# A change to a kernel

A Trainium2 kernel in raw Bass. Each change is traced through the code before it is run; then its result is given, and at the end why.

## The inputs

From the reference program:

~~~python
D_MODEL = 1024
BATCH = 1
SEQ = 1024
DEPTH = 1
DEC_BATCH = 1
DEC_SEQ = 32
PAST_LEN = 512
CHUNK = 64
D_LRU = 1024
N_LRU_BLOCKS = 8
LRU_BLOCK = D_LRU // N_LRU_BLOCKS
CONV_WIDTH = 4
LRU_C = 8.0
N_RET_HEADS = 8
RET_QK_DIM = 128
RET_V_DIM = 128
D_RET_QK = N_RET_HEADS * RET_QK_DIM
D_RET_V = N_RET_HEADS * RET_V_DIM
ROPE_BASE = 10000.0
N_GROUPS = 4
EXPERTS_PER_GROUP = 8
N_EXPERTS = N_GROUPS * EXPERTS_PER_GROUP
TOP_K = 2
D_EXPERT = 512
MOE_BLOCK = 128
EPS = 1e-6
IN_WIDTHS = (D_LRU, D_LRU, D_RET_QK, D_RET_QK, D_RET_V, D_RET_V, D_MODEL, D_MODEL)
D_IN = sum(IN_WIDTHS)
kernel_name = "hybrid_rglru_retention_hmoe_stream_step"
~~~

The reference program's inputs, by name, type and shape:

~~~text
x_prompt: float32 [1, 1024, 1024]
x_sample: float32 [1, 32, 1024]
cache_conv: float32 [1, 1, 3, 1024]
state_lru: float32 [1, 1, 1024]
state_ret: float32 [1, 1, 8, 128, 128]
norm_mix_g: float32 [1, 1024]
w_in: float32 [1, 1024, 8192]
conv_w: float32 [1, 4, 1024]
conv_b: float32 [1, 1024]
lru_wa: float32 [1, 8, 128, 128]
lru_ba: float32 [1, 1024]
lru_wx: float32 [1, 8, 128, 128]
lru_bx: float32 [1, 1024]
lru_lambda: float32 [1, 1024]
ret_gn_g: float32 [1, 1024]
w_lru_o: float32 [1, 1024, 1024]
w_ret_o: float32 [1, 1024, 1024]
w_out: float32 [1, 1024, 1024]
norm_ffn_g: float32 [1, 1024]
w_router_group: float32 [1, 1024, 4]
b_router_group: float32 [1, 4]
w_router_expert: float32 [1, 1024, 32]
b_router_expert: float32 [1, 32]
w_exp_gate: float32 [1, 32, 1024, 512]
w_exp_up: float32 [1, 32, 1024, 512]
w_exp_down: float32 [1, 32, 512, 1024]
norm_final_g: float32 [1024]
~~~

## The kernel

This version passes the check below. Parts that the changes do not touch are left out, as marked.

~~~python
from contextlib import ExitStack
import numpy as np
import concourse.bass as bass
from concourse import mybir
F32 = mybir.dt.float32
F32R = mybir.dt.float32r
U32 = mybir.dt.uint32
I32 = mybir.dt.int32
ALU = mybir.AluOpType
ACT = mybir.ActivationFunctionType
AX = mybir.AxisListType
ds = bass.ds
P = 128
D = 1024
KD = D // P
SEQ = 1024
DEC = 32
PAST = 512
T = SEQ + DEC
NT = SEQ // P
NTILE = NT + 1
# ... lines 22 to 31 left out
PER_GROUP = 8
E = GROUPS * PER_GROUP
FE = 512
KF = FE // P
CHUNK_W = 4 * FE
SLOTS = 96
# ... lines 38 to 73 left out
    scale = float(P) ** -0.5
# ... lines 75 to 100 left out
    def __init__(self, eng, sem, base=0):
        self.eng, self.sem, self.base, self.n = eng, sem, base, 0
# ... lines 103 to 113 left out
        sb = lambda n, s, d=F32: ctx.enter_context(nc.sbuf_tensor(n, s, d))
        sem = lambda n: R.spend(ctx.enter_context(nc.semaphore(f"job_{n}")))
# ... lines 116 to 119 left out
        self.w_hi = [sb(f"w_hi{s}", [P, KD, P], F32R) for s in range(2)]
# ... lines 121 to 124 left out
        self.raw_in = [sem(f"raw_in{s}") for s in range(2)]
        self.hi_done = [sem(f"hi_done{s}") for s in range(2)]
# ... lines 127 to 133 left out
        self.M, self.before = M, before
# ... lines 135 to 148 left out
    def column(self, pe, s, turn, c, x_hi, x_lo, before_k=lambda k: None):
# ... lines 150 to 161 left out
    def product(self, pe, s, turn, x_hi, x_lo, after=lambda c: None):
# ... lines 163 to 180 left out
        sb = lambda n, s, d=F32: ctx.enter_context(nc.sbuf_tensor(f"nm_{n}", s, d))
        sem = lambda n: R.spend(keep.enter_context(nc.semaphore(f"nm_{n}")))
        x = R.u.rearrange("p (c k t) -> p c k t", c=CT, k=KD)
        sq = [sb(f"square{b}", [P, KD, CW]) for b in range(2)]
        rms = [sb(f"rms{b}", [P, CW]) for b in range(2)]
        ones = sb("ones", [P, 4 * P])
        warm = sb("warm", [P, 2])
# ... lines 188 to 192 left out
        sq_done, summed = sem("sq_done"), sem("summed")
        rms_done, xn_done = sem("rms_done"), sem("xn_done")
        hi_done, lo_done = sem("hi_done"), sem("lo_done")
# ... lines 196 to 246 left out
        def square(c):
            if c == 2:
                act.wait_ge(summed, 1)
            for m, ks in enumerate(PARTS[c]):
                act.wait_ge(x_in[c][m], 16)
                act.activation(sq[c % 2][:, ks, :], x[:, c, ks, :], ACT.Square).then_inc(sq_done, 1)
        def root(c):
            act.wait_ge(summed, c + 1)
            if c == 2:
                act.wait_ge(xn_done, 2)
            act.activation(rms[c % 2][:], total[c % 2][:, 0:CW], ACT.Sqrt, bias=R.eps[:], scale=1.0 / D).then_inc(rms_done, 1)
        def hi(c):
            for m, ks in enumerate(HALVES):
                act.wait_ge(xn_done, 2 * c + m + 1)
                act.activation(M.xn_hi[:, ks, cols(c)], x[:, c, ks, :], ACT.Copy).then_inc(hi_done, 1)
# ... lines 262 to 287 left out
        st = Steps(dve, dve_step)
# ... lines 289 to 302 left out
        st.link(dve.scalar_tensor_tensor(out=sp_s[:], in0=sp_a[:], scalar=2.0, in1=sp_s[:],
                                         op0=ALU.mult, op1=ALU.add))
# ... lines 305 to 331 left out
        sb = lambda n, s, d=F32: ctx.enter_context(nc.sbuf_tensor(n, s, d))
        sem = lambda n: R.spend(keep.enter_context(nc.semaphore(f"lru_{n}")))
        psum = M.psum
        pg = [ctx.enter_context(nc.psum_tensor(f"lru_pg{g}", [P, 512], F32)) for g in range(2)]
# ... lines 336 to 342 left out
        mu = sb("mult", [P, XC])
# ... lines 344 to 362 left out
        LAST = KD - 1
# ... lines 364 to 513 left out
def merge(nc, keep, A, R, J, tag, gate_col, w_out_name, src, dst, following, before, pe_between=lambda pe, c, k: None,
          entry=None):
    M = J.M
    with ExitStack() as ctx:
        sb = lambda n, s, d=F32: ctx.enter_context(nc.sbuf_tensor(f"{tag}_{n}", s, d))
        sem = lambda n: R.spend(keep.enter_context(nc.semaphore(f"{tag}_{n}")))
# ... lines 520 to 627 left out
class Turns:
    ORDER = (("sc", 1), ("sc", 2), ("o", 0), ("o", 1), ("o", 2), ("vt", 0), ("vt", 1), ("vt", 2), ("ot", 0), ("kt", 0),
             ("ot", 1), ("kt", 1), ("ot", 2), ("kt", 2), ("kv", 0), ("kv", 1), ("kv", 2), ("sc", 0))
    FIRST = ORDER[5:8] + ORDER[9:14:2] + ORDER[14:]
    LAST = ORDER[0:5] + ORDER[8:13:2]
    def __init__(self, nc, ctx, keep, R):
        self.passed = R.passed
        self.bank = [ctx.enter_context(nc.psum_tensor(f"ret_turn{b}", [P, 4, P], F32)) for b in range(2)]
        self.free = [R.spend(keep.enter_context(nc.semaphore(f"ret_turn_free{b}"))) for b in range(2)]
        self.done = {s: R.spend(keep.enter_context(nc.semaphore(f"ret_{s}_done"))) for s in ("sc", "o", "vt", "ot", "kt", "kv")}
# ... lines 638 to 642 left out
        used = lambda some: sum(in_loop[p] == bank for p in some)
        mine = places[kind]
        before = sum(bank_of[p] == bank for p in mine[:mine.index((stage, c))])
# ... lines 646 to 650 left out
        b, before = self.at(kind, h, stage, c)
# ... lines 652 to 659 left out
        b, before = self.at(kind, h, stage, c)
# ... lines 661 to 663 left out
def retention(nc, keep, A, R, J, out_prompt, out_sample, following, earlier):
    M = J.M
    with ExitStack() as ctx:
        sb = lambda n, s, d=F32: ctx.enter_context(nc.sbuf_tensor(f"ret_{n}", s, d))
        sem = lambda n: R.spend(keep.enter_context(nc.semaphore(f"ret_{n}")))
# ... lines 669 to 681 left out
        on = sb("out_tokens", [P, NTILE, P])
# ... lines 683 to 700 left out
        STATE_STEPS = NT + 1
# ... lines 702 to 704 left out
        rows = lambda t: P if t < NT else DEC
# ... lines 706 to 845 left out
        def take(s, turn, dst, func, after=lambda c: None):
# ... lines 847 to 918 left out
        def gated(kind, step, head, before=lambda c: None):
# ... lines 920 to 1019 left out
class Router:
    def __init__(self, nc, ctx, R, H):
        sb = lambda n, s, d=F32: ctx.enter_context(nc.sbuf_tensor(f"rt_{n}", s, d))
        sem = lambda n: ctx.enter_context(nc.semaphore(f"rt_{n}"))
# ... lines 1024 to 1028 left out
        self.sample_rows_done = sem("sample_rows_done")
# ... lines 1030 to 1043 left out
        before = sb("before", [P, NTILE + 1, E])
# ... lines 1045 to 1054 left out
        bank = ctx.enter_context(nc.psum_tensor("rt_bank", [P, 512], F32))
# ... lines 1056 to 1059 left out
        g_in = sem("g_in")
# ... lines 1061 to 1070 left out
        def iota(n, ts):
            return R.const[:, CN_IOTA:CN_IOTA + n].unsqueeze(1).broadcast_to((P, ts.stop - ts.start, n))
# ... lines 1073 to 1079 stand in the diff
            self.hw = [sl(f"hot_w{k}", [P, NTILE, E]) for k in range(2)]
        def choose(dve, ts):
# ... lines 1082 to 1157 left out
        def weigh_slots(dve):
            for k in range(2):
                dve.tensor_tensor(self.hw[k][:], hot[k][:], wide(w[k], E), ALU.mult).then_inc(hw_done, 1)
        def weigh_over_rows(dve, k):
            st = self.steps
# ... lines 1163 to 1190 stand in the diff
        self.sample_rows = sample_rows
        def stage_out(act):
            act.wait_ge(st_turned, 1)
            act.activation(H.small[:], pst, ACT.Copy).then_inc(self.st_out, 1)
        self.stage_out = stage_out
        def scalar(act):
            act.wait_ge(g_in, 2)
# ... lines 1198 to 1246 left out
        self.vector, self.scalar, self.tensor = vector, scalar, tensor
        self.choose_early = lambda dve: choose(dve, EARLY)
# ... lines 1249 to 1255 stand in the diff
        sem = lambda n: keep.enter_context(nc.semaphore(f"op_{n}"))
        ps = lambda n, s: ctx.enter_context(nc.psum_tensor(f"op_{n}", s, F32))
        XR = H.XR
        w_raw = [R.u[:, k * D:(k + 1) * D] for k in range(KD)]
        w_hi = sb("w_hi", [P, KD, D], F32R)
        w_lo = sb("w_lo", [P, KD, D], F32R)
# ... lines 1262 to 1268 left out
        ss, rms, rstd = (sb(n, [P, NTILE]) for n in ("sum_sq", "rms", "rstd"))
# ... lines 1270 to 1278 left out
        out_done = [sem(f"out_done{n}") for n in range(2)]
        h_done = [sem(f"h_done{n}") for n in range(2)]
        h_stored, xf_stored = H.h_stored, H.xf_stored
        sq_done, rms_done = sem("sq_done"), sem("rms_done")
        rstd_done = sem("rstd_done")
        xf_done, gained = sem("xf_done"), sem("gained")
# ... lines 1285 to 1289 left out
        N2 = D // 512
        rows = lambda t: P if t < NT else DEC
        span = lambda t: slice(t * P, t * P + rows(t))
# ... lines 1293 to 1326 left out
        for name, at, n in (("w_router_group", 0, GROUPS), ("w_router_expert", GROUPS, E)):
# ... lines 1328 to 1341 left out
        def project(t, half, between=lambda: None):
# ... lines 1343 to 1495 left out
    p.projected = lambda eng: eng.wait_ge(out_done[1], NTILE)
    p.logits_out = lambda eng: eng.wait_ge(logit_out, NTILE)
    return p
class Chunks:
    FIRST = 8
    RAW = 15
# ... lines 1502 to 1508 stand in the diff
    sp.dma_start(H.raw[b][0], A["w_chunks"][Chunks.ID[e], c]).then_inc(H.raw_in[b], 16)
def experts(nc, keep, A, R, H, router, earlier, xf_rows, h_rows, outs):
    with ExitStack() as ctx:
        sb = lambda n, s, d=F32: ctx.enter_context(nc.sbuf_tensor(f"ex_{n}", s, d))
        sem = lambda n: keep.enter_context(nc.semaphore(f"ex_{n}"))
        ps = lambda n, s: ctx.enter_context(nc.psum_tensor(f"ex_{n}", s, F32))
        SPLIT, RAW, AT, N_CHUNKS = Chunks.SPLIT, Chunks.RAW, Chunks.AT, len(Chunks.ORDER)
        y_prompt, y_sample, conv_p, lru_p, conv_s, lru_s = outs
        w_hi = [sb(f"w_hi{c}", [P, CHUNK_W], F32R) for c in range(SPLIT)]
        H.raw += [view_twice(nc, ctx, f"ex_raw{c}", CHUNK_W) for c in range(Chunks.FIRST, RAW)]
        raw, w_lo = [x for x, _ in H.raw], [x for _, x in H.raw]
        XE, ROWS = 2, Routed.ROWS
        xe = [sb(f"rows{b}", [P, D]) for b in range(XE)]
        row = H.row
        x_hi, x_lo = sb("x_hi", [P, KD, SLOTS], F32R), sb("x_lo", [P, KD, SLOTS], F32R)
        sil, hid = sb("silu", [P, FE]), sb("hidden", [P, FE])
        h_hi, h_lo = sb("h_hi", [P, KF, SLOTS], F32R), sb("h_lo", [P, KF, SLOTS], F32R)
        y = [sb(f"y_rows{b}", [P, D]) for b in range(2)]
        pg, pu, ph = ps("gate", [P, FE]), ps("up", [P, FE]), ps("h_turned", [P, KF, P])
# ... lines 1528 to 1534 stand in the diff
        h_turned, h_hi_done, h_lo_done = sem("h_turned"), sem("h_hi_done"), sem("h_lo_done")
        y_done, y_added = sem("y_done"), sem("y_added")
# ... lines 1537 to 1543 stand in the diff
        router.late(ctx, py[1], g_fin[0:1, :].rearrange("p (a b) -> p a b", a=E))
        osem = lambda n: keep.enter_context(nc.semaphore(f"ov_{n}"))
        ov_wg = R.u[:, 0:KD * FE].rearrange("p (k n) -> p k n", k=KD)
        ov_wu = R.u[:, KD * FE:2 * KD * FE].rearrange("p (k n) -> p k n", k=KD)
        ov_wd = H.more[:, 0:KF * D].rearrange("p (k n) -> p k n", k=KF)
        ov_xt, ov_y = xe[0], y[0]
        ov_x_t = xe[1][:].rearrange("p (k n) -> p k n", k=KD)
        ov_hid_t = y[1][:, 0:KF * P].rearrange("p (k n) -> p k n", k=KF)
# ... lines 1552 to 1555 left out
        ov_h_turned, ov_h_out, ov_y_done = osem("h_turned"), osem("h_out"), osem("y_done")
        ov_w_copied, ov_weighed, ov_added, ov_put = osem("w_copied"), osem("weighed"), osem("added"), osem("put")
# ... lines 1558 to 1582 stand in the diff
            n_over = eng.value_load(H.over[0:1, E:E + 1], min_val=0, max_val=E)
            with eng.If(n_over > 0):
# ... lines 1585 to 1598 left out
    def sync(sp):
# ... lines 1600 to 1615 left out
        def each(i):
            e = listed(sp, i)
            sp.wait_ge(ov_weighed, i * (2 * NTILE) + 2)
            for dst, name in ((ov_wg, "w_exp_gate"), (ov_wu, "w_exp_up"), (ov_wd, "w_exp_down")):
                src = A[name][0, ds(e, 1)].rearrange("o (k p) n -> p (o k) n", p=P)
                sp.dma_start(dst, src).then_inc(ov_w_in, 16)
            def body(t, g, n):
                sp.wait_ge(ov_x_turned, g * 2)
# ... lines 1624 to 1639 stand in the diff
                sp.dma_start(al[t][0:n_rows(t), :], h_rows[span(t), :]).then_inc(al_in, 16)
            sp.wait_ge(al_done, NTILE)
            for t in LAST_FIRST:
                sp.dma_start(out_rows(t), al[t][0:n_rows(t), :]).then_inc(al_stored, 16)
            sp.wait_ge(al_stored, 16 * NTILE)
        start_at_one(sp, (ov_x_in, 16))
        sp.wait_ge(used, N_CHUNKS)
# ... lines 1647 to 1653 stand in the diff
            if e >= ROWS:
                pool.wait_ge(y_added, 16 * (e - ROWS + 1))
            pool.tensor_copy(row[e % ROWS][:], H.slots[:, Chunks.ID[e]:Chunks.ID[e] + 1]).then_inc(row_set, 1)
        def load(e):
            b = e % XE
            if e >= XE:
                pool.wait_ge(x_turned, 2 * (e - XE) + 2)
# ... lines 1661 to 1691 left out
        for s in range(E + 1):
            if s + 2 < E:
                load(s + 2)
            if 0 < s <= ADDED:
                store(s - 1)
        def indirect(out, out_at, in_, in_at, bound):
            return pool.indirect_dma_start(
                out=out, out_offset=out_at and bass.IndirectOffsetOnAxis(ap=out_at[:], axis=0),
# ... lines 1700 to 1720 stand in the diff
                pool.wait_ge(ov_added, g * 16)
                pool.sem_inc(ov_put, 1)
# ... lines 1723 to 1735 stand in the diff
            pe.matmul(out, a_hi, b_lo, start=False, stop=False)
            return pe.matmul(out, a_lo, b_hi, start=False, stop=last)
        def turn_x(e):
            b = e % XE
            pe.wait_ge(xe_in[b], 16 * (e // XE) + 16)
# ... lines 1741 to 1745 left out
        def up_or_gate(e, out, cs):
            for i, c in enumerate(cs):
                n = AT[e, c]
                pe.wait_ge(lo_done, n + 1)
                hi = w_hi[n % SPLIT][:].rearrange("p (k n) -> p k n", k=4)
                lo = w_lo[n % RAW].rearrange("p (k n) -> p k n", k=4)
                for k in range(4):
                    kk = 4 * i + k
                    ins = three(out[0:SLOTS, :], x_hi[:, kk, :], x_lo[:, kk, :], hi[:, k, :], lo[:, k, :],
                                kk == 0, kk == KD - 1)
                ins.then_inc(used, 1)
        def turn_h(e):
            pe.wait_ge(hid_done, e + 1)
            pe.wait_ge(h_lo_done, e)
# ... lines 1760 to 1769 stand in the diff
                lo = w_lo[n % RAW].rearrange("p (k n) -> p k n", k=2)
                for k in range(2):
                    kk = 2 * i + k
                    for m in range(N2):
                        at = slice(m * 512, m * 512 + 512)
                        ins = three(py[m][0:SLOTS, :], h_hi[:, kk, :], h_lo[:, kk, :], hi[:, k, at], lo[:, k, at],
                                    kk == 0, kk == KF - 1)
# ... lines 1777 to 1782 stand in the diff
                    n = AT[e, c]
                    pe.wait_ge(lo_done, n + 1)
                    hi = w_hi[n % SPLIT][:].rearrange("p (k n) -> p k n", k=2)
# ... lines 1786 to 1792 stand in the diff
        router.tensor(pe)
        turn_x(0)
        for s in range(E + 1):
            if s < E:
# ... lines 1797 to 1803 stand in the diff
                up_or_gate(s, pu, (2, 3))
            if s + 1 < E:
# ... lines 1806 to 1813 stand in the diff
            wait_alone(pe, ov_w_in, i * 48 + 48, R.passed)
            def body(t, g, n):
# ... lines 1816 to 1829 left out
                for k in range(KF):
                    ins = pe.transpose(ph[:, k, 0:n], hid[0:n, k * P:(k + 1) * P], R.ident[0:n, 0:n])
# ... lines 1832 to 1834 left out
                for m in range(N2):
                    for k in range(KF):
                        ins = pe.matmul(py[m][0:n, :], ov_hid_t[:, k, 0:n], ov_wd[:, k, m * 512:m * 512 + 512],
# ... lines 1838 to 1845 stand in the diff
        def hi(e, c):
            n = AT[e, c]
            act.wait_ge(H.raw_in[n % RAW], 16 * (n // RAW) + 16)
            if n >= SPLIT:
                act.wait_ge(used, n - SPLIT + 1)
            act.activation(w_hi[n % SPLIT][:], raw[n % RAW], ACT.Copy).then_inc(hi_done, 1)
        def x_part(e):
            for m in range(2):
                act.wait_ge(x_turned, 2 * e + m + 1)
# ... lines 1855 to 1861 stand in the diff
            act.activation(sil[0:SLOTS, :], pg[0:SLOTS, :], ACT.Silu).then_inc(silu_done, 1)
        def out_half(e, m, src):
            act.activation(y[e % 2][0:SLOTS, m * 512:m * 512 + 512], src[0:SLOTS, :], ACT.Copy,
                           scale=weight(e)).then_inc(y_done, 1)
        def out(e):
            act.wait_ge(used, AT[e, 5] + 1)
            if e == 0:
                router.scalar_weights(act)
            if e >= 2:
                act.wait_ge(y_added, 16 * (e - 1))
            for m in range(N2):
                out_half(e, m, py[m])
        act.wait_ge(R.cleared, 1)
        router.stage_out(act)
        earlier.projected(act)
        for c in range(3):
# ... lines 1878 to 1886 stand in the diff
            silu(s)
# ... lines 1888 to 1918 stand in the diff
                for m in range(2):
                    act.wait_ge(ov_x_turned, g * 2 + m + 1)
                    act.activation(ov_x_t[:, 4 * m:4 * m + 4, 0:n], px[m][:, :, 0:n], ACT.Copy).then_inc(ov_x_out, 1)
                act.wait_ge(ov_gu_done, g * 2 + 1)
                act.wait_ge(ov_hid_done, g)
                act.activation(sil[0:n, :], pg[0:n, :], ACT.Silu).then_inc(ov_silu_done, 1)
                act.wait_ge(ov_h_turned, g + 1)
                act.wait_ge(ov_y_done, g * 2)
                act.activation(ov_hid_t[:, :, 0:n], ph[:, :, 0:n], ACT.Copy).then_inc(ov_h_out, 1)
            over_tiles(act, i, body)
        start_at_one(act, (ov_x_out, 2), (ov_silu_done, 1), (ov_h_out, 1))
        over_experts(act, each, behind=behind)
# ... lines 1931 to 1937 stand in the diff
            for m in range(2):
                dve.wait_ge(x_hi_done, 2 * e + m + 1)
                dve.tensor_tensor(x_lo[:, 4 * m:4 * m + 4, :], px[m][:, :, 0:SLOTS],
# ... lines 1941 to 1947 stand in the diff
            dve.wait_ge(h_turned, e)
            dve.tensor_tensor(hid[0:SLOTS, :], sil[0:SLOTS, :], pu[0:SLOTS, :], ALU.mult).then_inc(hid_done, 1)
        dve.wait_ge(R.cleared, 1)
        earlier.logits_out(dve)
        router.vector(dve)
# ... lines 1953 to 1958 left out
        for s in range(E):
            lo(s, 3)
            if s:
                h_part(s - 1)
                lo(s - 1, 4)
                lo(s - 1, 5)
            hidden(s)
            if s + 1 < E:
                lo(s + 1, 0)
# ... lines 1968 to 2020 stand in the diff
                dve.wait_ge(ov_h_turned, g)
                dve.tensor_tensor(hid[0:n, :], sil[0:n, :], pu[0:n, :], ALU.mult).then_inc(ov_hid_done, 1)
# ... lines 2023 to 2035 left out
def view_twice(nc, ctx, name, width):
    with ExitStack() as plain:
        x = plain.enter_context(nc.sbuf_tensor(name, [P, width], F32))
    return x[:], ctx.enter_context(nc.sbuf_tensor(f"{name}_lo", [P, width], F32R))[:]
class Resident:
    def __init__(self, nc, ctx):
        sb = lambda n, s, d=F32: ctx.enter_context(nc.sbuf_tensor(n, s, d))
# ... lines 2043 to 2049 left out
        self.eps = sb("eps", [P, 1])
# ... lines 2051 to 2058 left out
    ROWS = 4
    def __init__(self, nc, ctx, R):
        sb = lambda n, s, d=F32: ctx.enter_context(nc.sbuf_tensor(f"h_{n}", s, d))
        self.more, more_lo = view_twice(nc, ctx, "raw_more", 4 * CHUNK_W)
        self.raw = [tuple(x[:, c * CHUNK_W:(c + 1) * CHUNK_W] for x in pair)
                    for pair in ((R.u, R.u_lo), (self.more, more_lo)) for c in range(4)]
        self.raw_in = [ctx.enter_context(nc.semaphore(f"raw_in{c}")) for c in range(Chunks.RAW)]
# ... lines 2066 to 2071 left out
        self.bias = sb("bias", [P, ROUT])
        self.slots = sb("slots", [SLOTS, E], U32)
        self.w_slot = sb("w_slot", [SLOTS, E])
        self.row = [sb(f"row{b}", [SLOTS, 1], U32) for b in range(self.ROWS)]
# ... lines 2076 to 2078 left out
def trunk_kernel(nc, A, outs):
    y_prompt, y_sample, conv_p, lru_p, ret_p, conv_s, lru_s, ret_s = outs
    merged_lru = nc.dram_tensor("merged_lru", (KD, P, T), F32).ap()
    merged = nc.dram_tensor("merged", (KD, P, T), F32).ap()
    h_rows = nc.dram_tensor("h_rows", (T, D), F32).ap()
    xf_rows = nc.dram_tensor("xf_rows", (T, D), F32).ap()
    with ExitStack() as ctx:
        R = Resident(nc, ctx)
# ... lines 2087 to 2122 left out
        H = Routed(nc, ctx, R)
        router = Router(nc, ctx, R, H)
# ... lines 2125 to 2153 left out
def kernel(**inputs):
# ... lines 2155 to 2158 left out
    arrays, A = {}, {}
# ... lines 2160 to 2166 left out
    for name, a in [(n, inputs[n]) for n in _INS] + [("w_chunks", chunks), ("par_columns", par), ("x_columns", columns),
# ... lines 2168 to 2170 left out
        A[name] = nc.dram_tensor(f"in_{name}", a.shape, mybir.dt.from_np(a.dtype), kind="ExternalInput").ap()
    outs = [nc.dram_tensor(f"out_{i}", shape, F32, kind="ExternalOutput").ap() for i, shape in enumerate(_OUTS)]
# ... lines 2173 to 2175 left out
~~~

## The check

Each version is built for the chip and then run in the instruction-level simulator with its race detector on. The run must end, and the outputs must be finite and agree with the reference within bounds. A version can fail by a data race, a semaphore race, a deadlock, NaN or inf, wrong values, a read of memory that it has not written, or a refusal by the build. The simulator fills memory that was never written with NaN and refuses most reads of bytes that still belong to an earlier tile. The race detector takes semaphore waits and drains, with what follows from them, as order. Queue order serves between TensorE's matmuls and transposes, except in the row-tile case below; on another engine it does not order a compute instruction's write after an earlier compute instruction's read, whatever the distance. It also counts as data races, when nothing orders them, two engines on one PSUM bank and 32-partition quadrant, reads included; two matmuls from different row tiles of one tiling mode into one bank and quadrant; and two Pool instructions in which different Q7 cores both read or both write the same 16 partitions, the cores being counted from each operand's start partition. A wait on an engine's compute instruction covers its earlier compute instructions. Most reads of SBUF or PSUM bytes last written under another tensor's name are refused, padding included.

## Change 1, to the kernel above

~~~diff
--- before.py
+++ after.py
@@ -1073,7 +1073,7 @@
         st = Steps(None, step)
         def late(ctx, slot_bank, scratch):
             self.pm = slot_bank[0:SLOTS, 0:E]
-            self.sample_row = [ctx.enter_context(nc.sbuf_tensor(f"rt_sample_row{k}", [SLOTS, 1], U32)) for k in range(2)]
+            self.sample_row = [ctx.enter_context(nc.sbuf_tensor(f"rt_sample_row{k}", [SLOTS, 1], U32)) for k in range(len(Chunks.IN_SLOTS))]
             self.no_row = ctx.enter_context(nc.sbuf_tensor("rt_no_row", [SLOTS, 1], U32))
             self.over_x = scratch
             sl = lambda n, sh: ctx.enter_context(nc.sbuf_tensor(f"rt_{n}", sh, F32))
@@ -1163,28 +1163,36 @@
             st.link(dve.tensor_scalar(fits[k][:], rank[k][:], float(SLOTS), None, ALU.is_ge))
             dve.wait_ge(hw_done, 2)
             st.link(dve.tensor_tensor(self.hw[k][:], self.hw[k][:], wide(fits[k], E), ALU.mult))
-        def weigh_over(dve):
+        def weigh_over_sum(dve):
             st = self.steps
             st.link(dve.tensor_tensor(H.w_over[:], self.hw[0][:], self.hw[1][:], ALU.add))
             st.link(dve.memset(ones[:], 1.0))
+        def weigh_over_scan(dve):
+            st = self.steps
             st.link(dve.tensor_tensor_scan(out=over_n[:], data0=ones[:], data1=over[:], initial=0.0,
                                            op0=ALU.mult, op1=ALU.add))
             st.link(dve.tensor_copy(over_f[:, E:E + 1], over_n[:, E - 1:E]))
             st.link(dve.tensor_tensor(over_n[:], over_n[:], over[:], ALU.mult))
             st.link(dve.tensor_scalar(ones[:], R.const[0:1, CN_IOTA:CN_IOTA + E], 1.0, None, ALU.add))
+        def weigh_over_place(dve):
+            st = self.steps
             st.link(dve.tensor_tensor(self.over_x, over_n[:].unsqueeze(1).broadcast_to((1, E, E)),
                                       ones[:].unsqueeze(2).broadcast_to((1, E, E)), ALU.is_equal))
+        def weigh_over_index(dve):
+            st = self.steps
             st.link(dve.tensor_tensor(self.over_x, self.over_x,
                                       R.const[0:1, CN_IOTA:CN_IOTA + E].unsqueeze(1).broadcast_to((1, E, E)),
                                       ALU.mult))
+        def weigh_over_list(dve):
+            st = self.steps
             st.link(dve.tensor_reduce(over_f[:, 0:E], self.over_x, AX.X, ALU.add))
             dve.tensor_copy(H.over[:], over_f[:]).then_inc(self.over_set, 1)
-        def sample_rows(dve, last_two):
+        def sample_rows(dve, in_slots):
             st = self.steps
             st.link(dve.tensor_scalar(slot_none[:], slot_f[:], float(SEQ), NOWHERE, ALU.is_lt, ALU.mult))
             st.link(dve.scalar_tensor_tensor(out=slot_none[:], in0=slot_f[:], scalar=-float(SEQ), in1=slot_none[:],
                                              op0=ALU.add, op1=ALU.add))
-            for k, e in enumerate(last_two):
+            for k, e in enumerate(in_slots):
                 dve.tensor_copy(self.sample_row[k][:], slot_none[:, e:e + 1]).then_inc(self.sample_rows_done, 1)
             st.link(dve.memset(slot_none[:, 0:1], NOWHERE))
             dve.tensor_copy(self.no_row[:], slot_none[:, 0:1]).then_inc(self.sample_rows_done, 1)
@@ -1249,7 +1257,9 @@
         self.place_early = lambda dve: place(dve, EARLY)
         self.rank_early, self.late = rank_early, late
         self.scalar_weights, self.tensor_weights = scalar_weights, tensor_weights
-        self.weigh_slots, self.weigh_over_rows, self.weigh_over = weigh_slots, weigh_over_rows, weigh_over
+        self.weigh_slots, self.weigh_over_rows = weigh_slots, weigh_over_rows
+        self.weigh_over_sum, self.weigh_over_scan, self.weigh_over_place = weigh_over_sum, weigh_over_scan, weigh_over_place
+        self.weigh_over_index, self.weigh_over_list = weigh_over_index, weigh_over_list
 def out_proj(nc, keep, A, R, H, router, merged, xf_rows, h_rows):
     with ExitStack() as ctx:
         sb = lambda n, s, d=F32: ctx.enter_context(nc.sbuf_tensor(f"op_{n}", s, d))
@@ -1502,7 +1512,8 @@
     SPLIT = 3
     ORDER = [(e, c) for s in range(E + 1)
              for e, cs in ((s, range(4)), (s - 1, (4, 5))) if 0 <= e < E for c in cs]
-    ID = [e for e in range(E) if e != PER_GROUP - 1] + [PER_GROUP - 1]
+    ID = [e for e in range(E) if e not in (PER_GROUP - 1, 2 * PER_GROUP - 1)] + [PER_GROUP - 1, 2 * PER_GROUP - 1]
+    IN_SLOTS = (E - 3, E - 2, E - 1)
     AT = {ec: n for n, ec in enumerate(ORDER)}
 def load_chunk(sp, A, H, e, c, n):
     b = n % Chunks.RAW
@@ -1528,7 +1539,9 @@
         px = [ps(f"x_turned{m}", [P, 4, P]) for m in range(2)]
         py = [ps(f"y{m}", [P, 512]) for m in range(2)]
         slot_ident = R.ident[0:SLOTS, 0:SLOTS]
+        hidden_parts = lambda e: (x_hi[:, 0:KF, :], x_lo[:, 0:KF, :]) if e == E - 1 else (h_hi[:], h_lo[:])
         hi_done, lo_done, used = sem("hi_done"), sem("lo_done"), sem("used")
+        pool_hi_done = sem("pool_hi_done")
         xe_in = [sem(f"xe_in{b}") for b in range(XE)]
         x_turned, x_hi_done, x_lo_done = sem("x_turned"), sem("x_hi_done"), sem("x_lo_done")
         silu_done, hid_done = sem("silu_done"), sem("hid_done")
@@ -1537,7 +1550,10 @@
         xe_set, row_set = sem("xe_set"), sem("row_set")
         N2 = D // 512
         LAST = E - 1
-        ADDED = E - 2
+        IN_SLOTS = Chunks.IN_SLOTS
+        ADDED = IN_SLOTS[0]
+        N_SLOTS = len(IN_SLOTS)
+        POOL_CASTS = ((LAST, 3), (LAST - 1, 5), (LAST, 5))
         weight = lambda e: H.w_slot[:, Chunks.ID[e]:Chunks.ID[e] + 1]
         g_fin = sb("fi_g", [P, D])
         router.unused = py[0][:]
@@ -1558,25 +1574,32 @@
         ov_passed = osem("passed")
         fsem = lambda n: keep.enter_context(nc.semaphore(f"fi_{n}"))
         free = [raw[n % RAW] for n in range(N_CHUNKS - RAW, N_CHUNKS - RAW + 6)]
-        fin = [free[t // 2][:, t % 2 * D:t % 2 * D + D] for t in range(NTILE)]
+        LAST_FIRST = [NT] + list(range(NT))
+        fin = [free[i // 2][:, i % 2 * D:i % 2 * D + D] for i in range(NTILE)]
         warm = sb("fi_warm", [1, 1])
         junk = free[5][:, 0:D]
-        ss, rms, rstd = (sb(f"fi_{n}", [P, NTILE + 2]) for n in ("sum_sq", "rms", "rstd"))
-        rows_in, rows_added, rows_done = fsem("rows_in"), fsem("rows_added"), fsem("rows_done")
+        ss, rms, rstd = (sb(f"fi_{n}", [P, NTILE + N_SLOTS]) for n in ("sum_sq", "rms", "rstd"))
+        base = [y[0], xe[0], xe[1]]
+        done = [y[1][0:SLOTS, :], free[4][0:SLOTS, D:2 * D], free[5][0:SLOTS, D:2 * D]]
+        rows_in = [fsem(f"rows_in{k}") for k in range(N_SLOTS)]
+        rows_added, rows_done = fsem("rows_added"), fsem("rows_done")
         rows_put, rows_kept = fsem("rows_put"), fsem("rows_kept")
         rows_voided, sample_stored = fsem("rows_voided"), fsem("sample_stored")
         al = [R.u[:, t * D:(t + 1) * D] for t in range(NT)] + [H.more[:, 0:D]]
         al_in, al_sq, al_rms, al_rstd, al_done = (fsem(f"all_{n}") for n in ("in", "sq", "rms", "rstd", "done"))
         al_stored = fsem("all_stored")
-        h_in = [fsem(f"h_in{t}") for t in range(NTILE)]
+        h_in = [fsem(f"h_in{i}") for i in range(NTILE)]
         g_in, st_stored, out_stored = fsem("g_in"), fsem("st_stored"), fsem("out_stored")
-        sq_done, rms_done, rstd_done, out_done = fsem("sq_done"), fsem("rms_done"), fsem("rstd_done"), fsem("out_done")
+        ss_set = fsem("ss_set")
+        sq_done, rms_done, rstd_done = fsem("sq_done"), fsem("rms_done"), fsem("rstd_done")
+        out_by_dve, out_by_pool = fsem("out_by_dve"), fsem("out_by_pool")
         n_rows = lambda t: P if t < NT else DEC
         span = lambda t: slice(t * P, t * P + n_rows(t))
-        LAST_FIRST = [NT] + list(range(NT))
-        tiles = [("tile", t) for t in LAST_FIRST]
-        ROOTS = tiles[0:5] + [("rows", 0)] + tiles[5:] + [("rows", 1)]
-        SCALED = tiles[0:7] + [("rows", 0)] + tiles[7:] + [("rows", 1)]
+        BY_POOL = (0, 1, 2, 4)
+        BY_DVE = (3, 5, 6, 7, 8)
+        STORED = (0, 1, 3, 5, 2, 6, 7, 8, 4)
+        BATCHES = ((0, 3), (3, 6), (6, NTILE + 1), (NTILE + 1, NTILE + 2), (NTILE + 2, NTILE + 3))
+        batch_of = lambda at: [lo <= at < hi for lo, hi in BATCHES].index(True)
         out_rows = lambda t: y_prompt[0, span(t), :] if t < NT else y_sample[0]
         def over_experts(eng, each, ahead=lambda: None, behind=lambda: None):
             eng.wait_ge(router.over_set, 1)
@@ -1624,16 +1647,21 @@
                 sp.dma_start(ov_xt[0:n, :], xf_rows[ds(t * P, n), :]).then_inc(ov_x_in, 16)
             over_tiles(sp, i, body)
         sp.wait_ge(y_added, 16 * ADDED)
-        for t in LAST_FIRST:
-            sp.dma_start(fin[t][0:n_rows(t), :], h_rows[span(t), :]).then_inc(h_in[t], 16)
         for i, t in enumerate(LAST_FIRST):
-            sp.wait_ge(out_done, i + 1)
-            sp.dma_start(out_rows(t), fin[t][0:n_rows(t), :]).then_inc(out_stored if t < NT else sample_stored, 16)
+            sp.wait_ge(used, N_CHUNKS - RAW + 1 + i // 2)
+            sp.dma_start(fin[i][0:n_rows(t), :], h_rows[span(t), :]).then_inc(h_in[i], 16)
+        for i in STORED:
+            t = LAST_FIRST[i]
+            if i in BY_POOL:
+                sp.wait_ge(out_by_pool, BY_POOL.index(i) + 1)
+            else:
+                sp.wait_ge(out_by_dve, BY_DVE.index(i) + 1)
+            sp.dma_start(out_rows(t), fin[i][0:n_rows(t), :]).then_inc(out_stored if t < NT else sample_stored, 16)
         def ahead():
             sp.wait_ge(out_stored, 16 * NT)
             sp.wait_ge(sample_stored, 16)
             sp.wait_ge(y_added, 16 * ADDED)
-            sp.wait_ge(rows_kept, 32)
+            sp.wait_ge(rows_kept, 16 * N_SLOTS)
         def behind():
             sp.wait_ge(ov_passed, 1)
             for t in LAST_FIRST:
@@ -1647,7 +1675,7 @@
         over_experts(sp, each, ahead, behind)
         sp.wait_ge(out_stored, 16 * NT)
         sp.wait_ge(sample_stored, 16)
-        sp.wait_ge(rows_put, 64)
+        sp.wait_ge(rows_put, 32 * N_SLOTS)
         sp.wait_ge(st_stored, 64)
     def gpsimd(pool):
         def rows_of(e):
@@ -1700,21 +1728,32 @@
                 in_=in_, in_offset=in_at and bass.IndirectOffsetOnAxis(ap=in_at[:], axis=0),
                 bounds_check=bound, oob_is_err=False)
         pool.wait_ge(y_added, 16 * ADDED)
-        for e in (ADDED, LAST):
+        for k, e in enumerate(IN_SLOTS):
             pool.wait_ge(x_turned, 2 * e + 2)
-            indirect(xe[e % XE][0:SLOTS, :], None, h_rows, row[e % ROWS], T - 1).then_inc(rows_in, 16)
-        pool.wait_ge(router.sample_rows_done, 3)
+            indirect(base[k][0:SLOTS, :], None, h_rows, row[e % ROWS], T - 1).then_inc(rows_in[k], 16)
+        for e, c in POOL_CASTS:
+            n = AT[e, c]
+            pool.wait_ge(H.raw_in[n % RAW], 16 * (n // RAW) + 16)
+            pool.wait_ge(used, n - SPLIT + 1)
+            pool.tensor_copy(w_hi[n % SPLIT][:], raw[n % RAW]).then_inc(pool_hi_done, 1)
+        pool.wait_ge(g_in, 16)
+        for i in BY_POOL:
+            x, n = fin[i], n_rows(LAST_FIRST[i])
+            pool.wait_ge(rstd_done, batch_of(i) + 1)
+            pool.scalar_tensor_tensor(out=x[0:n, :], in0=x[0:n, :], scalar=rstd[0:n, i:i + 1], in1=g_fin[0:n, :],
+                                      op0=ALU.mult, op1=ALU.mult).then_inc(out_by_pool, 1)
+        pool.wait_ge(router.sample_rows_done, N_SLOTS + 1)
         def ahead():
-            pool.wait_ge(rows_done, 2)
-            for e in (ADDED, LAST):
-                indirect(h_rows, row[e % ROWS], xe[e % XE][0:SLOTS, :], None, T - 1).then_inc(rows_kept, 16)
+            pool.wait_ge(rows_done, N_SLOTS)
+            for k, e in enumerate(IN_SLOTS):
+                indirect(h_rows, row[e % ROWS], base[k][0:SLOTS, :], None, T - 1).then_inc(rows_kept, 16)
         def behind():
-            for to in (row[ADDED % ROWS], row[LAST % ROWS], *router.sample_row):
+            for to in (*[row[e % ROWS] for e in IN_SLOTS], *router.sample_row):
                 pool.tensor_copy(to[:], router.no_row[:]).then_inc(rows_voided, 1)
-            pool.wait_ge(rows_voided, 4)
+            pool.wait_ge(rows_voided, 2 * N_SLOTS)
             pool.sem_inc(ov_passed, 1)
         def each(i):
-            pool.wait_ge(rows_kept, 32)
+            pool.wait_ge(rows_kept, 16 * N_SLOTS)
             def body(t, g, n):
                 wait_alone(pool, ov_weighed, g * 2 + 2, R.passed)
                 pool.dma_start(h_rows[ds(t * P, n), :], ov_y[0:n, :], accum_op=ALU.add).then_inc(ov_added, 16)
@@ -1723,13 +1762,19 @@
             over_tiles(pool, i, body)
         start_at_one(pool, (ov_put, 1))
         over_experts(pool, each, ahead, behind)
+        def put_sample(k):
+            pool.wait_ge(rows_done, k + 1)
+            indirect(y_sample[0], router.sample_row[k], done[k], None, DEC - 1).then_inc(rows_put, 16)
+        def put_prompt(k):
+            indirect(y_prompt[0], row[IN_SLOTS[k] % ROWS], done[k], None, SEQ - 1).then_inc(rows_put, 16)
         pool.wait_ge(sample_stored, 16)
-        for k, e in enumerate((ADDED, LAST)):
-            pool.wait_ge(rows_done, k + 1)
-            indirect(y_sample[0], router.sample_row[k], y[e % 2][0:SLOTS, :], None, DEC - 1).then_inc(rows_put, 16)
+        for k in range(N_SLOTS - 1):
+            put_sample(k)
         pool.wait_ge(out_stored, 16 * NT)
-        for e in (ADDED, LAST):
-            indirect(y_prompt[0], row[e % ROWS], y[e % 2][0:SLOTS, :], None, SEQ - 1).then_inc(rows_put, 16)
+        for k in range(N_SLOTS - 1):
+            put_prompt(k)
+        put_sample(N_SLOTS - 1)
+        put_prompt(N_SLOTS - 1)
     def tensor(pe):
         def three(out, a_hi, a_lo, b_hi, b_lo, first, last):
             pe.matmul(out, a_hi, b_hi, start=first, stop=False)
@@ -1760,10 +1805,12 @@
             for k in range(KF):
                 ins = pe.transpose(ph[:, k, 0:SLOTS], hid[0:SLOTS, k * P:(k + 1) * P], slot_ident)
             ins.then_inc(h_turned, 1)
-        def down(e):
+        def down(e, between=lambda: None):
             pe.wait_ge(h_lo_done, e + 1)
             pe.wait_ge(y_done, N2 * e)
             for i, c in enumerate((4, 5)):
+                if i:
+                    between()
                 n = AT[e, c]
                 pe.wait_ge(lo_done, n + 1)
                 hi = w_hi[n % SPLIT][:].rearrange("p (k n) -> p k n", k=2)
@@ -1777,6 +1824,7 @@
                 ins.then_inc(used, 1)
         def down_last(e):
             pe.wait_ge(h_lo_done, e + 1)
+            x, x_low = hidden_parts(e)
             for m, out in enumerate((pg, pu)):
                 at = slice(m * 512, m * 512 + 512)
                 for i, c in enumerate((4, 5)):
@@ -1786,7 +1834,7 @@
                     lo = w_lo[n % RAW].rearrange("p (k n) -> p k n", k=2)
                     for k in range(2):
                         kk = 2 * i + k
-                        ins = three(out[0:SLOTS, :], h_hi[:, kk, :], h_lo[:, kk, :], hi[:, k, at], lo[:, k, at],
+                        ins = three(out[0:SLOTS, :], x[:, kk, :], x_low[:, kk, :], hi[:, k, at], lo[:, k, at],
                                     kk == 0, kk == KF - 1)
                 ins.then_inc(used, 1)
         pe.wait_ge(R.cleared, 1)
@@ -1797,7 +1845,7 @@
                 pe.wait_ge(x_lo_done, 2 * s + 2)
                 pe.wait_ge(silu_done, s)
                 up_or_gate(s, pg, (0, 1))
-            if s:
+            if 0 < s < E:
                 turn_h(s - 1)
             if s < E:
                 pe.wait_ge(hid_done, s)
@@ -1806,8 +1854,10 @@
                 turn_x(s + 1)
             if s == 0:
                 router.tensor_weights(pe)
-            elif s < E:
+            elif s < LAST:
                 down(s - 1)
+            elif s == LAST:
+                down(s - 1, lambda: turn_h(LAST))
             else:
                 down_last(LAST)
         def each(i):
@@ -1838,8 +1888,8 @@
                                         start=(k == 0), stop=(k == KF - 1))
                     ins.then_inc(ov_y_done, 1)
             over_tiles(pe, i, body)
-        pe.wait_ge(y_done, N2 * ADDED)
-        pe.wait_ge(rows_added, N2 * 2)
+        pe.wait_ge(y_done, N2 * (ADDED + 1))
+        pe.wait_ge(rows_added, 1 + N2 * 2)
         start_at_one(pe, (ov_x_turned, 2), (ov_gu_done, 2), (ov_h_turned, 1), (ov_y_done, 2))
         over_experts(pe, each)
     def scalar(act):
@@ -1855,7 +1905,7 @@
                 act.activation(x_hi[:, 4 * m:4 * m + 4, :], px[m][:, :, 0:SLOTS], ACT.Copy).then_inc(x_hi_done, 1)
         def h_part(e):
             act.wait_ge(h_turned, e + 1)
-            act.activation(h_hi[:], ph[:, :, 0:SLOTS], ACT.Copy).then_inc(h_hi_done, 1)
+            act.activation(hidden_parts(e)[0], ph[:, :, 0:SLOTS], ACT.Copy).then_inc(h_hi_done, 1)
         def silu(e):
             act.wait_ge(used, AT[e, 1] + 1)
             act.wait_ge(hid_done, e)
@@ -1878,9 +1928,49 @@
             hi(0, c)
         router.scalar(act)
         x_part(0)
+        def square(x, n, at, to=junk):
+            act.activation(to[0:n, :], x, ACT.Square, accum_out=ss[0:n, at:at + 1]).then_inc(sq_done, 1)
+        def square_tile(i):
+            n = n_rows(LAST_FIRST[i])
+            act.wait_ge(h_in[i], 16)
+            square(fin[i][0:n, :], n, i)
+        def square_rows(k, added):
+            act.wait_ge(rows_added, added)
+            square(base[k][0:SLOTS, :], SLOTS, NTILE + k)
+        def root(b):
+            lo, hi = BATCHES[b]
+            act.wait_ge(sq_done, hi)
+            act.activation(rms[:, lo:hi], ss[:, lo:hi], ACT.Sqrt, bias=R.eps[:], scale=1.0 / D).then_inc(rms_done, 1)
+        def last_step():
+            act.wait_ge(ss_set, 1)
+            act.wait_ge(used, N_CHUNKS - RAW + 6)
+            square_tile(0)
+            hi(LAST - 1, 4)
+            silu(LAST)
+            h_part(LAST - 1)
+            square_tile(1)
+            square_tile(2)
+            act.activation(warm[:], R.eps[0:1, :], ACT.Sqrt)
+            hi(LAST, 4)
+            root(0)
+            h_part(LAST)
+            for i in range(3, 6):
+                square_tile(i)
+            root(1)
+            for i in range(6, NTILE):
+                square_tile(i)
+            square_rows(0, 1)
+            root(2)
+            square_rows(1, 1 + N2)
+            root(3)
+            square_rows(2, 1 + 2 * N2)
+            root(4)
         for s in range(E):
             if s >= 2:
                 out(s - 2)
+            if s == LAST:
+                last_step()
+                break
             hi(s, 3)
             if s:
                 hi(s - 1, 4)
@@ -1888,31 +1978,19 @@
             if s:
                 h_part(s - 1)
                 hi(s - 1, 5)
-            if s + 1 < E:
-                hi(s + 1, 0)
-                x_part(s + 1)
-                hi(s + 1, 1)
-                hi(s + 1, 2)
-        act.activation(warm[:], R.eps[0:1, :], ACT.Sqrt)
-        hi(LAST, 4)
-        hi(LAST, 5)
-        h_part(LAST)
-        def root(x, n, at, squared, rooted, i, to=junk):
-            act.activation(to[0:n, :], x, ACT.Square, accum_out=ss[0:n, at:at + 1]).then_inc(squared, 1)
-            act.wait_ge(squared, i + 1)
-            act.activation(rms[0:n, at:at + 1], ss[0:n, at:at + 1], ACT.Sqrt, bias=R.eps[0:n, :],
-                           scale=1.0 / D).then_inc(rooted, 1)
-        for i, (kind, t) in enumerate(ROOTS):
-            if kind == "tile":
-                act.wait_ge(h_in[t], 16)
-                root(fin[t][0:n_rows(t), :], n_rows(t), t, sq_done, rms_done, i)
-            else:
-                act.wait_ge(rows_added, N2 * (t + 1))
-                root(xe[(ADDED + t) % XE][0:SLOTS, :], SLOTS, NTILE + t, sq_done, rms_done, i)
+            hi(s + 1, 0)
+            x_part(s + 1)
+            hi(s + 1, 1)
+            hi(s + 1, 2)
         def behind():
             act.wait_ge(al_in, 16 * NTILE)
             for i, t in enumerate(LAST_FIRST):
-                root(al[t][0:n_rows(t), :], n_rows(t), t, al_sq, al_rms, i, raw[Chunks.FIRST][:, 0:D])
+                n = n_rows(t)
+                act.activation(raw[Chunks.FIRST][0:n, 0:D], al[t][0:n, :], ACT.Square,
+                               accum_out=ss[0:n, t:t + 1]).then_inc(al_sq, 1)
+                act.wait_ge(al_sq, i + 1)
+                act.activation(rms[0:n, t:t + 1], ss[0:n, t:t + 1], ACT.Sqrt, bias=R.eps[0:n, :],
+                               scale=1.0 / D).then_inc(al_rms, 1)
         def each(i):
             def body(t, g, n):
                 act.wait_ge(ov_gu_done, g * 2)
@@ -1931,7 +2009,10 @@
     def vector(dve):
         def lo(e, c):
             n = AT[e, c]
-            dve.wait_ge(hi_done, n + 1)
+            if (e, c) in POOL_CASTS:
+                dve.wait_ge(pool_hi_done, POOL_CASTS.index((e, c)) + 1)
+            else:
+                dve.wait_ge(hi_done, n + 1 - sum(AT[ec] < n for ec in POOL_CASTS))
             dve.tensor_tensor(w_lo[n % RAW], raw[n % RAW], w_hi[n % SPLIT][:].bitcast(F32),
                               ALU.subtract).then_inc(lo_done, 1)
         def x_part(e):
@@ -1941,7 +2022,8 @@
                                   x_hi[:, 4 * m:4 * m + 4, :].bitcast(F32), ALU.subtract).then_inc(x_lo_done, 1)
         def h_part(e):
             dve.wait_ge(h_hi_done, e + 1)
-            dve.tensor_tensor(h_lo[:], ph[:, :, 0:SLOTS], h_hi[:].bitcast(F32), ALU.subtract).then_inc(h_lo_done, 1)
+            hi, low = hidden_parts(e)
+            dve.tensor_tensor(low, ph[:, :, 0:SLOTS], hi.bitcast(F32), ALU.subtract).then_inc(h_lo_done, 1)
         def hidden(e):
             dve.wait_ge(silu_done, e + 1)
             dve.wait_ge(used, AT[e, 3] + 1)
@@ -1968,53 +2050,80 @@
                 x_part(s + 1)
                 lo(s + 1, 1)
                 lo(s + 1, 2)
-            if s in (12, 16):
-                router.weigh_over_rows(dve, s // 4 - 3)
+            if s in (12, 14):
+                router.weigh_over_rows(dve, s // 2 - 6)
+            if s == 16:
+                router.weigh_over_sum(dve)
+            if s == 18:
+                router.weigh_over_scan(dve)
             if s == 20:
-                router.weigh_over(dve)
+                router.weigh_over_place(dve)
+            if s == 21:
+                router.weigh_over_index(dve)
             if s == 22:
-                router.sample_rows(dve, (Chunks.ID[ADDED], Chunks.ID[LAST]))
-        lo(LAST, 4)
-        lo(LAST, 5)
-        h_part(LAST)
+                router.weigh_over_list(dve)
+            if s == 24:
+                router.sample_rows(dve, [Chunks.ID[e] for e in IN_SLOTS])
+            if s == 25:
+                dve.memset(ss[:], 1.0).then_inc(ss_set, 1)
         def add_rows(k, m, src):
-            e = ADDED + k
             at = slice(m * 512, m * 512 + 512)
-            dve.wait_ge(rows_in, 32)
-            dve.scalar_tensor_tensor(out=xe[e % XE][0:SLOTS, at], in0=src[0:SLOTS, :], scalar=weight(e),
-                                     in1=xe[e % XE][0:SLOTS, at], op0=ALU.mult,
+            dve.wait_ge(rows_in[k], 16)
+            dve.scalar_tensor_tensor(out=base[k][0:SLOTS, at], in0=src[0:SLOTS, :], scalar=weight(IN_SLOTS[k]),
+                                     in1=base[k][0:SLOTS, at], op0=ALU.mult,
                                      op1=ALU.add).then_inc(rows_added, 1)
-        def scaled(dst, x, n, at, inverted, i, done):
-            dve.reciprocal(rstd[0:n, at:at + 1], rms[0:n, at:at + 1]).then_inc(inverted, 1)
-            dve.wait_ge(inverted, i + 1)
+        def turned_round(b):
+            lo, hi = BATCHES[b]
+            dve.wait_ge(rms_done, b + 1)
+            dve.reciprocal(rstd[:, lo:hi], rms[:, lo:hi]).then_inc(rstd_done, 1)
+        def scaled(dst, x, n, at, done):
+            dve.wait_ge(rstd_done, batch_of(at) + 1)
             dve.scalar_tensor_tensor(out=dst, in0=x, scalar=rstd[0:n, at:at + 1],
                                      in1=g_fin[0:n, :], op0=ALU.mult, op1=ALU.mult).then_inc(done, 1)
+        def scaled_tile(i):
+            n = n_rows(LAST_FIRST[i])
+            scaled(fin[i][0:n, :], fin[i][0:n, :], n, i, out_by_dve)
+        def scaled_rows(k):
+            scaled(done[k], base[k][0:SLOTS, :], SLOTS, NTILE + k, rows_done)
+        dve.wait_ge(y_done, N2 * (ADDED + 1))
+        dve.wait_ge(rows_in[0], 16)
+        dve.tensor_tensor(base[0][0:SLOTS, :], base[0][0:SLOTS, :], y[ADDED % 2][0:SLOTS, :],
+                          ALU.add).then_inc(rows_added, 1)
+        lo(LAST, 4)
+        turned_round(0)
+        h_part(LAST)
+        lo(LAST, 5)
         dve.wait_ge(g_in, 16)
-        for i, (kind, t) in enumerate(SCALED):
-            if i == 4:
-                dve.wait_ge(used, AT[ADDED, 5] + 1)
-                for m in range(N2):
-                    add_rows(0, m, py[m])
-            if i == 6:
-                for m, src in enumerate((pg, pu)):
-                    dve.wait_ge(used, AT[LAST, 4 + m] + 1)
-                    add_rows(1, m, src)
-            dve.wait_ge(rms_done, ROOTS.index((kind, t)) + 1)
-            if kind == "tile":
-                x = fin[t][0:n_rows(t), :]
-                scaled(x, x, n_rows(t), t, rstd_done, i, out_done)
-                continue
-            e = ADDED + t
-            dve.wait_ge(y_added, 16 * ADDED)
-            scaled(y[e % 2][0:SLOTS, :], xe[e % XE][0:SLOTS, :], SLOTS, NTILE + t, rstd_done, i, rows_done)
+        dve.wait_ge(used, AT[LAST - 1, 5] + 1)
+        for m in range(N2):
+            add_rows(1, m, py[m])
+        turned_round(1)
+        scaled_tile(3)
+        scaled_tile(5)
+        turned_round(2)
+        scaled_tile(6)
+        scaled_tile(7)
+        for m, src in enumerate((pg, pu)):
+            dve.wait_ge(used, AT[LAST, 4 + m] + 1)
+            add_rows(2, m, src)
+        scaled_tile(8)
+        scaled_rows(0)
+        turned_round(3)
+        scaled_rows(1)
+        turned_round(4)
+        scaled_rows(2)
         def behind():
             for i, t in enumerate(LAST_FIRST):
-                x = al[t][0:n_rows(t), :]
+                n = n_rows(t)
+                x = al[t][0:n, :]
                 dve.wait_ge(al_rms, i + 1)
-                scaled(x, x, n_rows(t), t, al_rstd, i, al_done)
+                dve.reciprocal(rstd[0:n, t:t + 1], rms[0:n, t:t + 1]).then_inc(al_rstd, 1)
+                dve.wait_ge(al_rstd, i + 1)
+                dve.scalar_tensor_tensor(out=x, in0=x, scalar=rstd[0:n, t:t + 1], in1=g_fin[0:n, :],
+                                         op0=ALU.mult, op1=ALU.mult).then_inc(al_done, 1)
         def each(i):
             e = listed(dve, i)
-            dve.wait_ge(rows_kept, 32)
+            dve.wait_ge(rows_kept, 16 * N_SLOTS)
             def body(t, g, n):
                 dve.wait_ge(ov_silu_done, g + 1)
                 dve.wait_ge(ov_gu_done, g * 2 + 2)
~~~

### Trace

1. Hunks in order.
- Router: `sample_row` grows from 2 to 3 `[SLOTS, 1]` tensors. `weigh_over` is cut into five parts, and `sample_rows` takes a list of three.
- Chunks: `ID` moves experts 7 and 15 to the end; `IN_SLOTS` = (29, 30, 31).
- `experts` set-up: `hidden_parts`, `pool_hi_done`, `POOL_CASTS`, per-slot `rows_in`, `base`, `done`, `ss_set`, `out_by_dve`, `out_by_pool`, `BATCHES`; `fin` is now indexed by load position.
- sync: tile loads gated on `used`, stores in `STORED` order, new totals.
- gpsimd: three gathers, three weight casts, four tile scalings, three pairs of puts.
- tensor: `turn_h(LAST)` moves inside `down(LAST - 1)`; `down_last` reads `hidden_parts`.
- scalar: `last_step` replaces the body at s = 31 and the tail.
- vector: new `lo` waits, router parts at s = 12 to 24, `ss` memset at 25, new tail.

2. Chunk numbers. For 1 ≤ e and c < 4, AT = 4 + 6(e-1) + c. Thus (31,0..3) = 184..187, (30,4) = 188, (30,5) = 189, (31,4) = 190, (31,5) = 191, and `N_CHUNKS` is 192. Slots n % 3 run 187→1, 188→2, 189→0, 190→1, 191→2.

3. Are the Pool casts safe in `w_hi`? `pool.wait_ge(used, n - SPLIT + 1)` gives 185, 187 and 189, so the slot's previous chunks 184, 186 and 188 have been consumed. TensorE waited on `lo_done` for each, so VectorE's read is covered too. ScalarE's hi(30,4) waits for 186 and hi(31,4) for 188, which covers Pool's write of 187. Raw slots wait 16·12+16 = 208. Closed.

4. `lo` counts. ScalarE casts 0..186, then 188, then 190. For 188 the wait is 189 - 1 = 188, which its 188th increment meets; for 190 it is 191 - 2 = 189, also met. The Pool waits are 1, 2 and 3 in Pool order. VectorE still issues 187, 188, 189, 190, 191, so `lo_done` stays in chunk order. The overwriting of raw by `w_lo` follows Pool's read, since `pool_hi_done` is waited first.

5. Does the last round deadlock?
- TensorE at s = 31 runs gate (184, 185), `turn_h(30)`, up (186, 187), `down(30)` chunk 188, `turn_h(31)`, chunk 189; `down_last` follows at s = 32.
- Pool reaches cast 187 after `y_added` 464 (store 28, fed by `out(28)` at ScalarE s = 30) and `x_turned` 64 (from `turn_x(31)` at PE s = 30).
- ScalarE: `out(29)` needs `used` 184. `square_tile(0)` needs `used` 183 and a load that sync gates on 178. hi(30,4) needs 186, `silu(31)` 186 and `hid_done` 31, `h_part(30)` `h_turned` 31. None needs up or down of this round.
- VectorE: lo 187, `h_part(30)`, lo 188, lo 189 (Pool needs 187, reached by chunk 186), `hidden(31)` at `used` 188. Then `turn_h(31)` has `hid_done` 32 and `h_lo_done` 31.
- VectorE's tail: lo 190 and `turned_round(0)` need ScalarE's three squares, hi(31,4) and `root(0)`, which wait only on loads and `used` 188. `h_part(31)` follows `h_turned` 32, and lo 191 Pool's third cast.
No cycle.

6. `hidden_parts(31)` puts hidden data in `x_hi[:, 0:4, :]` and the same part of `x_lo`. Could TensorE still read gate/up operands there? `act.wait_ge(h_turned, 32)` is met by a transpose after chunk 187, so those matmuls are covered; VectorE's x_part reads come before `x_lo_done` 64, which TensorE waited on. Meanwhile `down(30)` keeps `h_hi` for chunk 189. Closed.

7. PSUM. `turn_h(31)` writes the `ph` bank amid the open `py` groups: different banks, so the Trainium skill's PSUM page on first_mm clearing a bank does not reach `py`. Readers of `ph` for e = 30 finished by `h_lo_done` 31. `py` is rewritten by `down(30)` after `y_done` 60 from `out(29)`. `pg` and `pu` are overwritten by `down_last` after `hid_done` 32.

8. Slots 29 to 31. `base[0]` = `y[0]`: last used by expert 28, whose store is covered by 16·29 = 464. Expert 29 goes to `y[1]`, and no `out(30)` follows. `base[1]` and `base[2]` are `xe[0]`, `xe[1]`, gathered after `x_turned` 62 and 64. `done[0]` = `y[1]` is written by `scaled_rows(0)` after the chain `rstd_done` 3, `sq_done` 10, `rows_added` 1, so the earlier add's read of `y[1]` is ordered. `done[1]` and `done[2]` occupy unused upper halves of `free[4]` and `free[5]`.

9. Values. `ID[29..31]` = 31, 7, 15, three different groups. If both choices of a token lie in one group, as the two-slot form already required of 31 and 7, no token is in two of these slots. The base gather waits for every other expert's addition. `rows_added` runs 1, 3, 5; ScalarE waits match, and TensorE's tail waits 5.

10. Batches. Ends 3, 6, 10, 11, 12 equal the square counts at each root. The `[:, lo:hi]` reads touch all 128 partitions, and the sample tile and slot rows fill fewer: `dve.memset(ss[:], 1.0)` fills the rest and `act.wait_ge(ss_set, 1)` orders it. Pool indices 0, 1, 2, 4 and VectorE's 3, 5, 6, 7, 8 cover nine tiles; `STORED` lists each once.

11. Tile loads: `used` ≥ 178 + i//2 frees chunks 177..181, whose buffers no later chunk uses. `junk` lies in the buffer of chunk 182, freed by `used` 183.

12. `square_tile(1)` and `square_tile(2)` both write `junk` on ScalarE with no wait between; the removed `root` waited after each square. Is that a race? Nothing reads `junk`, so no write follows a read; it is only write after write in one queue. The PSUM page calls ScalarE's queue strict FIFO. The stated check names write-after-read as the unordered case; write-after-write is not named, so this stays a residual risk rather than a finding.

13. Pool legality: `tensor_copy` and `scalar_tensor_tensor` use SBUF only and start at partition 0, so core shares match. The Trainium skill does not say whether Pool takes the fused form. `fin[i]` is scaled after its square, through `rstd_done`.

14. Router parts: `g_fin[0:1]` is scratch until s = 22, where `over_set` is raised; the line that loads `g_fin` is left out. `sample_rows_done` reaches 3 + 1 = 4, as Pool waits. Five more semaphores are added, with the total left out; SBUF growth is a few bytes.

15. No certain fault appears. Ranked risks are the unwaited `junk` rewrites, then the Pool fused instruction, then unseen placement of the `g_fin` load. The riskiest new access, Pool's `w_hi` writes between ScalarE's, is closed by `pool.wait_ge(used, n - SPLIT + 1)` with `pool_hi_done`. A pass is forecast.

Verdict before the run: it passes the check (chance of passing: 71 in 100).

### Result

The version was refused by the build.

~~~text
ValueError: I-8326: Engine Pool is invalid for TensorScalarPtr instruction. Must be DVE. A scalar_tensor_tensor runs only on the Vector engine (DVE), and the compiler refuses the program. Use nc.vector.scalar_tensor_tensor
  line 2282, in kernel: trunk_kernel(nc, A, outs)
  line 2241, in trunk_kernel: @program.gpsimd
  line 2244, in _: ex.gpsimd(pool)
  line 1743, in gpsimd: pool.scalar_tensor_tensor(out=x[0:n, :], in0=x[0:n, :], scalar=rstd[0:n, i:i + 1], in1=g_fin[0:n, :],
~~~

## Trying a fix

The build refuses `pool.scalar_tensor_tensor`, line 1743 in `gpsimd`: its instruction, TensorScalarPtr, runs only on the Vector engine. Change 1 set this off by giving tiles `BY_POOL` = (0, 1, 2, 4) to Pool with VectorE's fused form. Steps 13 and 15 held it only as a doubt. A repair that leaves the whole scaling of these tiles to Pool must form x times `rstd` times `g_fin` with instructions that Pool has. Moving the four tiles to VectorE would undo the split, and a `tensor_scalar` with a pointer scalar may be refused under the same instruction name. Two `tensor_tensor` products do it, with the `rstd` column broadcast. The second reads the first's output, so a wait must stand between; `out_by_pool` then counts two per tile, and sync must wait for 2, 4, 6 and 8. No other printed Pool line uses the fused form.

~~~diff
--- before.py
+++ after.py
@@ -1654,5 +1654,5 @@
             t = LAST_FIRST[i]
             if i in BY_POOL:
-                sp.wait_ge(out_by_pool, BY_POOL.index(i) + 1)
+                sp.wait_ge(out_by_pool, 2 * BY_POOL.index(i) + 2)
             else:
                 sp.wait_ge(out_by_dve, BY_DVE.index(i) + 1)
@@ -1738,9 +1738,11 @@
             pool.tensor_copy(w_hi[n % SPLIT][:], raw[n % RAW]).then_inc(pool_hi_done, 1)
         pool.wait_ge(g_in, 16)
-        for i in BY_POOL:
+        for j, i in enumerate(BY_POOL):
             x, n = fin[i], n_rows(LAST_FIRST[i])
             pool.wait_ge(rstd_done, batch_of(i) + 1)
-            pool.scalar_tensor_tensor(out=x[0:n, :], in0=x[0:n, :], scalar=rstd[0:n, i:i + 1], in1=g_fin[0:n, :],
-                                      op0=ALU.mult, op1=ALU.mult).then_inc(out_by_pool, 1)
+            pool.tensor_tensor(x[0:n, :], x[0:n, :], rstd[0:n, i:i + 1].broadcast_to((n, D)),
+                               ALU.mult).then_inc(out_by_pool, 1)
+            pool.wait_ge(out_by_pool, 2 * j + 1)
+            pool.tensor_tensor(x[0:n, :], x[0:n, :], g_fin[0:n, :], ALU.mult).then_inc(out_by_pool, 1)
         pool.wait_ge(router.sample_rows_done, N_SLOTS + 1)
         def ahead():
~~~

Both products are plain `tensor_tensor` on SBUF from partition 0, in the old order of multiplication, and the odd counts of `out_by_pool` order the second behind the first. The even counts release the stores only after both products; no semaphore or space is added. The remaining risks are the broadcast operand on Pool and faults that the refusal hid, chiefly the unwaited `junk` rewrites on ScalarE. These keep a pass likely but not certain. Chance of passing: 70 in 100.

The patched version failed with a data race.

~~~text
RaceCondition: Single-core race (core 0)
WRITE(u) without proper synchronization with prior op WRITE(u) which is Activation instruction #811, but this WRITE is only synchronized with Activation instructions through #807.
Prior Instruction I-13626 : ACT Activation wait:S[fi_h_in0]>=16 out=[dt.float32@u_set+4096:[[8448, 32], [1, 1024]], dt.float32@ex_fi_sum_sq_set:[[12, 32], [1, 1]]] in=[dt.float32@ex_raw12_set:[[2048, 32], [1, 1024]], 0, 1, 0] func=ActivationFunctionType.Square  update:S[fi_sq_done]++1
Current Instruction I-13636 : ACT Activation wait:S[fi_h_in1]>=16 out=[dt.float32@u_set+4096:[[8448, 128], [1, 1024]], dt.float32@ex_fi_sum_sq_set+1:[[12, 128], [1, 1]]] in=[dt.float32@ex_raw12_set+1024:[[2048, 128], [1, 1024]], 0, 1, 0] func=ActivationFunctionType.Square  update:S[fi_sq_done]++1
~~~

### A second try, on top of the first

The first fault is gone: the build took Pool's two products, and a second fault that the refusal hid now shows. Both named writes are ScalarE squares into `u` at 4096, which is `junk`: the prior one, I-13626, is `square_tile(0)` (32 rows, `fi_h_in0`) and the current one, I-13636, is `square_tile(1)` (128 rows, `fi_h_in1`). ScalarE is synchronized with its own instructions only through #807, short of #811. The removed `root` waited on its count after every square; change 1's `square` does not, and step 12 left this as a residual risk. Each square must wait for the one before. Squares run in the order of `at`, 0 to 11, so `sq_done` reaches `at` just then. Placed in `square`, the wait covers the later tiles and `square_rows` as well.

~~~diff
--- before.py
+++ after.py
@@ -1932,4 +1932,6 @@
         x_part(0)
         def square(x, n, at, to=junk):
+            if at:
+                act.wait_ge(sq_done, at)
             act.activation(to[0:n, :], x, ACT.Square, accum_out=ss[0:n, at:at + 1]).then_inc(sq_done, 1)
         def square_tile(i):
~~~

Squares 0 to 8 are the tiles and 9 to 11 the slot rows, so each wait names exactly the increments of earlier squares on the same engine; it orders every rewrite of `junk` and cannot deadlock. No semaphore or space is added. Pool's products have not been shown to run in order yet, and another race may sit behind this one in the new tail, though its buffer reuses trace as ordered. Chance of passing: 80 in 100.

The patched version passed the check.

The pass confirms that Pool takes `tensor_tensor` with the broadcast `rstd` column and that the new waits order the squares; the patched version was not run on a chip. The patch cures the fault and keeps Pool's share of the tiles. Nothing printed reads `junk`, so the added waits protect no value in the printed code; they supply the order that the check asks for. The waits at 3, 6, 10 and 11 repeat those of `root`. A second scratch tile would be another place, though alternate squares would still need a wait.

## Why change 1 failed

The deciding rule is the message's: Pool does not take this opcode, so no schedule, value or shape matters. Before change 1 the same operation stood in `scaled`, as `dve.scalar_tensor_tensor`, and the engine protected it.

The second fault has its own rule: in this check ScalarE's queue order does not serve for two writes to the same bytes, even when nothing reads them. Before the change, the wait inside `root` stood between the squares.

On a chip. The build refuses this version, so no program exists and nothing reaches a chip.

The trace in hindsight. Step 13 left the opcode open but still began with "Pool legality: `tensor_copy` and `scalar_tensor_tensor` use SBUF only and start at partition 0". Operand memory and start partition were checked, and the engine's permission for the opcode was not. The printed code gave a hint, not proof: every other printed `scalar_tensor_tensor` is issued on `dve`, while Pool's printed compute is `tensor_copy`. Step 15 ranked this doubt below the `junk` rewrites, and forecast a pass.

Step 12 found the right kind of fault on the right tile, but it named `square_tile(1)` and `square_tile(2)` where the message names `square_tile(0)` and `square_tile(1)`, and it set the fault aside because write-after-write "is not named". The check's text lets queue order serve between TensorE instructions; that left ScalarE's rewrites without an order, and the removed wait was the clue.

Step 8 called the upper halves under `done[1]` and `done[2]` unused. They lie in `raw[1]` and `raw[2]`, parts of `R.u`, which the overflow branch overwrites through `ov_wg` and `ov_wu` and reloads through `al` in `behind()`. No printed wait orders the `al` loads against the later puts that read these halves, though Pool's `behind()` has by then replaced the row indices of those puts with `no_row`. The patched version keeps that overlap.

To carry over. When a change moves an instruction from VectorE to Pool, check that Pool accepts that opcode, not only its operands' memory and partitions; by this message `scalar_tensor_tensor` is for the Vector engine alone. When a change drops the only wait that orders two writes of one scratch tile on an engine other than TensorE, put an order back or give the writes separate tiles, even if nothing reads the tile.
